# A change to a kernel

A Trainium2 kernel in raw Bass for eight cores. Each change is traced through the code before it is run; then its result is given, and at the end why.

## The inputs

From the reference program:

~~~python
D_MODEL = 2048
BATCH = 2
SEQ = 4096
DEPTH = 1
N_MEM = 256
ATT_HEAD_DIM = 128
ATT_WIDTH = D_MODEL // 2
ATT_HEADS = ATT_WIDTH // ATT_HEAD_DIM
MOBA_BLOCK = 256
MOBA_TOPK = 3
Q_CHUNK = 64
SGU_WIDTH = D_MODEL // 2
SGU_CHUNK = 128
SGU_GROUP_DIM = 128
SGU_GROUPS = SGU_WIDTH // SGU_GROUP_DIM
MEM_HEADS = 4
MEM_WIDTH = D_MODEL // 2
MEM_HEAD_DIM = MEM_WIDTH // MEM_HEADS
N_BRANCH = 3
DN_ALPHA = (2 * DEPTH) ** 0.25
DN_BETA = (8 * DEPTH) ** -0.25
LN_EPS = 1e-5
IN_WIDTHS = (ATT_WIDTH, ATT_WIDTH, ATT_WIDTH, ATT_WIDTH,
             SGU_WIDTH, SGU_WIDTH, SGU_WIDTH,
             MEM_WIDTH, MEM_WIDTH,
             N_BRANCH * D_MODEL)
def setup_inputs(seed: int = 0) -> dict:
    key = jax.random.key(seed)
    ks = jax.random.split(key, 32)
    def nrm(k, shape, fan_in, scale=1.0):
        return jax.random.normal(k, shape, jnp.float32) * (scale * fan_in ** -0.5)
    in_scales = (1.0, 1.0, DN_BETA, 1.0, DN_BETA, DN_BETA, 1.0, 1.0, 1.0, 1.0)
    w_in = jnp.concatenate([nrm(ks[10 + i], (D_MODEL, w), D_MODEL, sc)
                            for i, (w, sc) in enumerate(zip(IN_WIDTHS, in_scales))], axis=1)
    return {
        'x': jax.random.normal(ks[0], (BATCH, SEQ, D_MODEL), jnp.float32),
        'mem': jax.random.normal(ks[1], (BATCH, N_MEM, D_MODEL), jnp.float32),
        'w_in': w_in,
        'w_mem_k': nrm(ks[2], (D_MODEL, MEM_WIDTH), D_MODEL),
        'w_mem_v': nrm(ks[3], (D_MODEL, MEM_WIDTH), D_MODEL, DN_BETA),
        'w_s': nrm(ks[4], (SGU_GROUPS, SGU_CHUNK, SGU_CHUNK), SGU_CHUNK),
        'b_s': 1.0 + 0.1 * jax.random.normal(ks[5], (SGU_GROUPS, SGU_CHUNK), jnp.float32),
        'ln_v_g': 1.0 + 0.02 * jax.random.normal(ks[6], (SGU_WIDTH,), jnp.float32),
        'ln_v_b': 0.02 * jax.random.normal(ks[7], (SGU_WIDTH,), jnp.float32),
        'w_branch_attn': nrm(ks[8], (ATT_WIDTH, D_MODEL), ATT_WIDTH, DN_BETA),
        'w_branch_sgu': nrm(ks[9], (SGU_WIDTH, D_MODEL), SGU_WIDTH, DN_BETA),
        'w_branch_mem': nrm(ks[20], (MEM_WIDTH, D_MODEL), MEM_WIDTH, DN_BETA),
        'w_out': nrm(ks[21], (D_MODEL, D_MODEL), D_MODEL, DN_BETA),
        'ln_g': 1.0 + 0.02 * jax.random.normal(ks[22], (D_MODEL,), jnp.float32),
        'ln_b': 0.02 * jax.random.normal(ks[23], (D_MODEL,), jnp.float32),
    }
~~~

## The kernel

This version passes the check below. Parts that the changes do not touch are left out, as marked.

~~~python
import concourse.bass as bass
import concourse.mybir as mybir
import numpy as np
from contextlib import ExitStack
from concourse.bass_utils import run_bass_kernel_spmd
F32 = mybir.dt.float32
BF16 = mybir.dt.bfloat16
AF = mybir.ActivationFunctionType
ALU = mybir.AluOpType
AX = mybir.AxisListType
BIGM = 1.0e4
SCALE_A = 128.0 ** -0.5
SCALE_C = 256.0 ** -0.5
DN_ALPHA = 2.0 ** 0.25
LN_EPS = 1e-5
KB = 1024
class Sem:
    def __init__(self, handle, name, counts):
        self.handle, self.name, self.n = handle, name, 0
        self.known = counts.get(name)
        self.now = {}
    def up(self, *event, by=1):
        self.n += by
        self.now[event] = self.n
        return by
    def value(self, event):
        return self.known[event] if self.known is not None else 0
class Engine:
    def __init__(self, h):
        self.h, self.past = h, {}
    def wait_ge(self, sem, *event):
        v = sem.value(event)
        if v > self.past.get(sem.name, 0):
            self.h.wait_ge(sem.handle, v)
            self.past[sem.name] = v
class Banks:
    def __init__(self, known):
        self.known, self.now, self.emptied, self.turn = known, {}, {}, {}
    def take(self, pe, ring, tile, *emptied_by):
        i = self.turn.get(ring, 0)
        self.turn[ring] = i + 1
        bank = ring[i % len(ring)]
        for sem, *event in self.emptied.get(bank, ()):
            pe.wait_ge(sem, *event)
        self.emptied[bank] = emptied_by
        self.now[tile] = bank
        return bank
    def of(self, *tile):
        return self.known[tile] if self.known else 0
# ... lines 50 to 65 left out
UNITS = attention_units()
NU = len(UNITS)
LAST = {half: max(i for i, u in enumerate(UNITS) if u[0] == half) for half in range(2)}
FIRST = {half: min(i for i, u in enumerate(UNITS) if u[0] == half) for half in range(2)}
LAG = 4
def k_pos(g, r):
    return g if r == 0 else 8 + 3 * g + r - 1
def build(counts, places):
    nc = bass.Bass("TRN2", target_bir_lowering=False)
    di = lambda name, shape: nc.dram_tensor(name, shape, F32, kind="ExternalInput").ap()
# ... lines 76 to 96 left out
    out_d = nc.dram_tensor("out", [8, 128, 2048], F32, kind="ExternalOutput").ap()
    kT_d = nc.dram_tensor("kT_scr", [8, 128, 4096], BF16).ap()
    v_d = nc.dram_tensor("v_scr", [8, 128, 32, 128], BF16).ap()
    sel_d = nc.dram_tensor("sel_scr", [8, 128, 128], BF16).ap()
    den_d = nc.dram_tensor("den_scr", [8, 2, 4, 512], F32).ap()
    rec_d = nc.dram_tensor("rec_scr", [8, 2, 512], F32).ap()
    with ExitStack() as st:
        sbt = lambda name, shape, dt: st.enter_context(nc.sbuf_tensor(name, shape, dt))
        sems = []
        def sem(name):
            s = Sem(st.enter_context(nc.semaphore(name)), name, counts)
            sems.append(s)
            return s
        banks = Banks(places)
        R_XT = sbt("R_XT", [128, 16 * KB], BF16)
        R_Y = sbt("R_Y", [128, 24 * KB], BF16)
        R_MG = sbt("R_MG", [128, 16 * KB], BF16)
        R_P = sbt("R_P", [128, 42 * KB], BF16)
# ... lines 115 to 132 left out
        PS = [st.enter_context(nc.psum_tensor("ps%d" % i, [128, 512], F32)) for i in range(8)]
        def P(kb, n, dt=BF16):
            o = int(kb * 512)
            return R_P[:, o:o + n] if dt == BF16 else R_P[:, o:o + 2 * n].bitcast(F32)
        xT = R_XT[:, :].rearrange("p (k t) -> p k t", k=16)
        Y = R_Y[:, :].rearrange("p (c t) -> p c t", c=24)
# ... lines 139 to 146 left out
        trilf = P(80, 128, F32)
        kso = [P(32 + 2 * i, 1024) for i in range(4)]
        vso = P(40, 8192).rearrange("p (h t d) -> p h t d", h=8, t=8)
        xc = [P(12 * i, 6144).rearrange("p (k t) -> p k t", k=16) for i in range(2)]
        kst = [P(32 + 6 * i, 3072).rearrange("p (h t) -> p h t", h=8) for i in range(2)]
        vst = [P(44 + 6 * i, 3072).rearrange("p (h t d) -> p h t d", h=8, t=3) for i in range(2)]
        memT = P(24, 4096).rearrange("p (k m) -> p k m", k=16)
        m_w = [1024 - 128 * g for g in range(8)]
        m_off = [2 * sum(m_w[:g]) for g in range(8)]
        mask = P(0, 9216)
        bsb = P(24, 1024, F32)
        mvt = [otmp[:, 128 * i:128 * i + 128].bitcast(BF16) for i in range(2)]
        pT = [P(32 + i, 512) for i in range(8)]
        gu, szg = P(40, 1024), P(42, 1024)
        sz = [P(44 + 2 * i, 1024) for i in range(2)]
        sm = P(48, 128, F32).rearrange("p (t n) -> p t n", t=8)
        sel = P(48.5, 128, F32).rearrange("p (t n) -> p t n", t=8)
        top8 = P(49, 64, F32).rearrange("p (t e) -> p t e", t=8)
        selb, selT = P(49.25, 128), P(49.5, 128)
        mtmp = P(50, 512, F32)
        dsb = [P(52 + 2 * i, 512, F32) for i in range(2)]
        qT = [P(56 + 2 * i, 1024) for i in range(2)]
        kt_sb = [R_MG[:, i * 4096:(i + 1) * 4096] for i in range(2)]
        vh_sb = [R_MG[:, 8192 + i * 4096:8192 + (i + 1) * 4096].rearrange("p (n d) -> p n d", n=32) for i in range(2)]
        mkT = P(76, 2048).rearrange("p (c m) -> p c m", c=8)
        mvv = P(80, 2048).rearrange("p (t c) -> p t c", t=2)
        qc = [P(kb, 2048).rearrange("p (c t) -> p c t", c=2) for kb in (40, 4)]
        szc = [P(8 + 4 * i, 2048).rearrange("p (c t) -> p c t", c=2) for i in range(2)]
        gate = [P(16 + 4 * i, 1024, F32) for i in range(3)]
        wbr_sb = [[P(44 + 6 * p + 2 * br, 1024).rearrange("p (k n) -> p k n", k=8) for br in range(3)] for p in range(2)]
        m0, m1 = rden[:], otmp[:]
        wo_at = [[P(0, 8192), P(28, 8192), P(72, 6144), R_XT[:, 0:8192]][q].rearrange("p (k n) -> p k n", n=512) for q in range(4)]
        wo_end = P(56, 2048).rearrange("p (k n) -> p k n", n=512)
        wo_kc = lambda q, kc: wo_end[:, kc - 12, :] if q == 2 and kc >= 12 else wo_at[q][:, kc, :]
        rr = [R_XT[:, 8192 + i * 4096:12288 + i * 4096].bitcast(F32) for i in range(2)]
        rr += [R_Y[:, i * 4096:(i + 1) * 4096].bitcast(F32) for i in range(4)]
        lng_b, lnb_b = R_Y[:, 16384:20480].bitcast(F32), R_Y[:, 20480:24576].bitcast(F32)
        l_ident, l_tri, l_trilf, l_wst, l_bs, l_memT = [sem("l_" + n) for n in "ident tri trilf wst bs memT".split()]
        l_past, l_addc, l_lnvg, l_lnvb, l_lng, l_lnb = [sem("l_" + n) for n in "past addc lnvg lnvb lng lnb".split()]
        l_xo = [sem("l_xo%d" % i) for i in range(9)]
        l_vg = [[sem("l_vg%d%d" % (half, i)) for i in range(9 - half)] for half in range(2)]
        l_wk = [sem("l_wk%d" % i) for i in range(8)]
        l_va = [[sem("l_va%d%d" % (i, j)) for j in range(2)] for i in range(2)]
        l_xc = [sem("l_xc%d" % i) for i in range(2)]
        l_ws = [sem("l_ws%d" % i) for i in range(4)]
        l_kt = [sem("l_kt%d" % i) for i in range(2)]
        l_vh = [sem("l_vh%d" % i) for i in range(2)]
        l_mask = [sem("l_mask%d" % g) for g in range(8)]
        l_wbr = [[sem("l_wbr%d%d" % (p, br)) for br in range(3)] for p in range(2)]
        l_wo = [[sem("l_wo%d%d" % (q, j)) for j in range(2)] for q in range(4)]
        l_den = [sem("l_den%d" % i) for i in range(2)]
        l_rec = [sem("l_rec%d" % i) for i in range(2)]
        l_rr = [sem("l_rr%d" % i) for i in range(6)]
        st_ko = [sem("st_ko%d" % i) for i in range(4)]
        st_vo = [sem("st_vo%d" % i) for i in range(2)]
        st_k = [sem("st_k%d" % i) for i in range(2)]
        st_v = [[sem("st_v%d%d" % (i, j)) for j in range(2)] for i in range(2)]
        st_sel = sem("st_sel")
        st_den = [sem("st_den%d" % i) for i in range(2)]
        st_rec = [sem("st_rec%d" % i) for i in range(2)]
        st_out = [[sem("st_out%d%d" % (i, j)) for j in range(4 if i == 1 else 2)] for i in range(6)]
        pe_kv, pe_proj, pe_att, pe_mix, pe_mem, pe_br, pe_o = [sem("pe_" + n) for n in "kv proj att mix mem br o".split()]
        act_kv, act_proj, act_exp, act_ln, act_mem, act_vg = [sem("act_" + n) for n in "kv proj exp ln mem vg".split()]
        dve_c, dve_kv, dve_sel, dve_msk, dve_fin, dve_ln, dve_mix, dve_mem, dve_mrg, dve_o, dve_vg = [
            sem("dve_" + n) for n in "c kv sel msk fin ln mix mem mrg o vg".split()]
        W = []
        for c in range(8):
            W += [("q", 0, wA[0])] * (c == 7) + [("mk", c, wmk[c]), ("mv", c, wmv[c])]
        W += [("z", 0, wA[24]), ("zg", 0, wA[48]), ("u", 0, wA[32])]
        for h in range(1, 8):
            W += [("q", h, wA[h]), ("zg", h, wA[48 + h]), ("u", h, wA[32 + h]), ("z", h, wA[24 + h])]
        for c in range(4):
            W += [("qc", 2 * c + i, wA[56 + 2 * c + i]) for i in range(2)] + [("zc", 2 * c + i, wA[64 + 2 * c + i]) for i in range(2)]
        for fc in range(16):
            W += [("g%d" % br, fc, wA[72 + br * 16 + fc]) for br in range(3)]
        slot_of, before_of, last_of = {}, {}, {}
        for i, (n, c, _) in enumerate(W):
            sl = i % 4 if i < 62 else (i - 62) % 3
            slot_of[n, c], before_of[n, c], last_of[sl] = sl, last_of.get(sl), (n, c)
        KV_ON_ACT = lambda t, half: (t + half) % 2 == 0
        PIECES = [[slice(w * j, w * j + w) for j in range(2048 // w)] for w in [1024] * 7 + [512]]
        O_ORDER = [(tt, q) for tt in range(2) for q in range(3)] + [(0, 3), (1, 3)] + [(tt, q) for tt in range(2, 8) for q in range(4)]
        ALL8, SCORES, SIDE, PAIR = tuple(range(8)), (4, 5, 6, 7), (4, 5, 6, 7, 3), (6, 7)
        def pool_program(h):
            e = Engine(h)
            def load_vg(half, i, k0, k1):
                s = l_vg[half][i]
                h.dma_start(out=wB[:, half, k0:k1, :], in_=wBvg[half][:, k0:k1, :]).then_inc(s.handle, s.up(by=16))
            for kc in range(2):
                h.dma_start(out=xT[:, kc:kc + 1, :], in_=xo[0][:, kc:kc + 1, :]).then_inc(l_xo[kc].handle, l_xo[kc].up(by=16))
                load_vg(0, kc, kc, kc + 1)
            load_vg(1, 0, 0, 2)
            for i in range(1, 8):
                h.dma_start(out=xT[:, 2 * i:2 * i + 2, :], in_=xo[i]).then_inc(l_xo[i + 1].handle, l_xo[i + 1].up(by=16))
                load_vg(0, i + 1, 2 * i, 2 * i + 2)
                load_vg(1, i, 2 * i, 2 * i + 2)
            e.wait_ge(l_vg[1][6])
            for hd in range(8):
                if hd == 2:
                    e.wait_ge(l_vg[1][7])
                h.dma_start(out=wk_sb[hd], in_=wA[8 + hd]).then_inc(l_wk[hd].handle, l_wk[hd].up(by=16))
            for half in range(2):
                e.wait_ge(pe_proj, "vg", 3, 7, half)
                for j in range(2):
                    ks = slice(8 * j, 8 * j + 8)
                    s = l_va[half][j]
                    h.dma_start(out=wB[:, half, ks, :], in_=wBva[half][:, ks, :]).then_inc(s.handle, s.up(by=16))
            h.dma_start(out=identb[:], in_=ident_d).then_inc(l_ident.handle, l_ident.up(by=16))
            h.dma_start(out=trib[:], in_=tril_d).then_inc(l_tri.handle, l_tri.up(by=16))
            source = {(n, c): src for n, c, src in W}
            def stream(*names):
                for name, c in names:
                    if before_of[name, c]:
                        e.wait_ge(pe_proj, *before_of[name, c], 1)
                    s = l_ws[slot_of[name, c]]
                    h.dma_start(out=ws[slot_of[name, c]], in_=source[name, c]).then_inc(s.handle, s.up(name, c, by=16))
            e.wait_ge(dve_ln, "vn", 7)
            for g in range(8):
                if g >= 2:
                    e.wait_ge(pe_kv, "v", g - 2, 2, 1)
                h.dma_start(out=xc[g % 2], in_=xc_d[g]).then_inc(l_xc[g % 2].handle, l_xc[g % 2].up(g, by=16))
                if g == 0:
                    h.dma_start(out=memT, in_=memTl).then_inc(l_memT.handle, l_memT.up(by=16))
                if g >= 1:
                    stream(("mk", g - 1), ("mv", g - 1))
            stream(("q", 0), ("mk", 7), ("mv", 7), ("z", 0), ("zg", 0), ("u", 0))
            for hd in range(1, 8):
                stream(("q", hd), ("zg", hd), ("u", hd), ("z", hd))
            def load_wbr(fc):
                for br in range(3):
                    if fc >= 2:
                        e.wait_ge(pe_br, fc - 2, 1, br)
                    s = l_wbr[fc % 2][br]
                    h.dma_start(out=wbr_sb[fc % 2][br], in_=wbr[br, fc]).then_inc(s.handle, s.up(fc, by=16))
            def load_wo(q):
                for j in range(2):
                    s = l_wo[q][j]
                    cut = 12 if q == 2 else 8
                    if j == 0:
                        h.dma_start(out=wo_at[q][:, 0:cut, :], in_=wo[q][:, 0:cut, :]).then_inc(s.handle, s.up(by=16))
                    elif q == 2:
                        h.dma_start(out=wo_end, in_=wo[q][:, 12:16, :]).then_inc(s.handle, s.up(by=16))
                    else:
                        h.dma_start(out=wo_at[q][:, 8:16, :], in_=wo[q][:, 8:16, :]).then_inc(s.handle, s.up(by=16))
            for c in range(4):
                stream(("qc", 2 * c), ("qc", 2 * c + 1), ("zc", 2 * c), ("zc", 2 * c + 1))
                if c == 1:
                    e.wait_ge(dve_fin, 7, 1, "y")
                    e.wait_ge(pe_att, "pv", 7, NU // 4 - 1)
                    load_wbr(0)
                    load_wbr(1)
            stream(("g0", 0), ("g1", 0), ("g2", 0))
            for fc in range(1, 16):
                stream(("g0", fc), ("g1", fc), ("g2", fc))
                if fc + 1 < 16:
                    load_wbr(fc + 1)
                if fc in (3, 6, 9):
                    e.wait_ge(pe_mem, "pv", 3, 1, 1)
                    e.wait_ge(dve_mem, 3, 1, "y1")
                    load_wo(fc // 3 - 1)
            e.wait_ge(pe_proj, "g2", 15, 1)
            load_wo(3)
        def sp_program(h):
            e = Engine(h)
            e.wait_ge(l_vg[1][7])
            h.dma_start(out=past_s[:], in_=past_d.rearrange("p (t n) -> p t n", t=8)).then_inc(l_past.handle, l_past.up(by=16))
            h.dma_start(out=addc[:], in_=addc_d.rearrange("p (t n) -> p t n", t=8)).then_inc(l_addc.handle, l_addc.up(by=16))
            h.dma_start(out=lnvg_b, in_=lnvg_d.partition_broadcast(128)).then_inc(l_lnvg.handle, l_lnvg.up(by=16))
            h.dma_start(out=lnvb_b, in_=lnvb_d.partition_broadcast(128)).then_inc(l_lnvb.handle, l_lnvb.up(by=16))
            h.dma_start(out=wst, in_=wsT_d).then_inc(l_wst.handle, l_wst.up(by=16))
            h.dma_start(out=trilf, in_=tril_d).then_inc(l_trilf.handle, l_trilf.up(by=16))
            for hd in range(8):
                e.wait_ge(act_kv, "ko", hd)
                e.wait_ge(dve_kv, "ko", hd)
                h.dma_start(out=kT_d[hd][:, 0:1024], in_=kso[hd % 4]).then_inc(st_ko[hd % 4].handle, st_ko[hd % 4].up(hd, by=16))
            for half in range(2):
                e.wait_ge(act_kv, "vo", 6 if half == 0 else 7, half)
                e.wait_ge(dve_kv, "vo", 7 if half == 0 else 6, half)
                h.dma_start(out=v_d[4 * half:4 * half + 4, :, 0:8, :].rearrange("h p n d -> p h n d"), in_=vso[:, 4 * half:4 * half + 4]).then_inc(
                    st_vo[half].handle, st_vo[half].up(by=16))
            for g in range(8):
                e.wait_ge(act_kv, "k", g, 6)
                e.wait_ge(dve_kv, "k", g, 7)
                p0 = 1024 + 384 * g
                h.dma_start(out=kT_d[:, :, p0:p0 + 384].rearrange("h d t -> d h t"), in_=kst[g % 2]).then_inc(st_k[g % 2].handle, st_k[g % 2].up(g, by=16))
                for half in range(2):
                    e.wait_ge(act_kv, "v", g, 2 if half == 0 else 1, half)
                    e.wait_ge(dve_kv, "v", g, 1 if half == 0 else 2, half)
                    n0 = 8 + 3 * g
                    s = st_v[g % 2][half]
                    h.dma_start(out=v_d[4 * half:4 * half + 4, :, n0:n0 + 3, :].rearrange("h p n d -> p h n d"), in_=vst[g % 2][:, 4 * half:4 * half + 4]).then_inc(
                        s.handle, s.up(g, by=16))
                    if g == 7 and half == 0:
                        store_sel(h, e, 0)
            def load_kt(hd):
                h.dma_start(out=kt_sb[hd % 2], in_=kT_d[hd]).then_inc(l_kt[hd % 2].handle, l_kt[hd % 2].up(hd, by=16))
            def load_vh(hd):
                h.dma_start(out=vh_sb[hd % 2], in_=v_d[hd]).then_inc(l_vh[hd % 2].handle, l_vh[hd % 2].up(hd, by=16))
            def load_mask(hd, g):
                if hd >= 1:
                    e.wait_ge(dve_msk, hd - 1, max(i for i, u in enumerate(UNITS) if any(k[0] == g for k, _, _ in u[2])))
                e.wait_ge(st_sel, hd)
                src = sel_d[hd].rearrange("(n t) q -> n (t q)", t=8)[2 * g:2 * g + 2, 128 * g:1024].partition_broadcast(128)
                dst = mask[:, m_off[g]:m_off[g] + 2 * m_w[g]].rearrange("p (a w) -> p a w", a=2)
                h.dma_start(out=dst, in_=src).then_inc(l_mask[g].handle, l_mask[g].up(hd, by=16))
            for i in range(4):
                e.wait_ge(st_ko[i], 4 + i)
            e.wait_ge(st_k[0], 6)
            e.wait_ge(st_k[1], 7)
            e.wait_ge(pe_proj, "mv", 7, 1)
            h.dma_start(out=bsb, in_=bs_d.partition_broadcast(128)).then_inc(l_bs.handle, l_bs.up(by=16))
            e.wait_ge(pe_kv, "v", 7, 2, 0)
            load_kt(0)
            for g in range(3):
                load_mask(0, g)
            e.wait_ge(pe_kv, "v", 7, 2, 1)
            for half in range(2):
                e.wait_ge(st_vo[half])
                for p in range(2):
                    e.wait_ge(st_v[p][half], 6 + p)
            load_vh(0)
            for g in range(3, 8):
                load_mask(0, g)
            def turn_sums(hd, half):
                e.wait_ge(dve_fin, hd, half, "d")
                s = st_den[half]
                h.dma_start(out=den_d[hd, half], in_=dsb[half][0:128:32, :]).then_inc(s.handle, s.up(hd, by=16))
                e.wait_ge(s, hd)
                h.dma_start(out=dq[:, half], in_=den_d[hd, half].rearrange("j (p q) -> p j q", q=16)).then_inc(l_den[half].handle, l_den[half].up(hd, by=16))
            def hand_round(hd, half):
                e.wait_ge(dve_fin, hd, half, "r")
                s = st_rec[half]
                h.dma_start(out=rec_d[hd, half:half + 1].rearrange("o (p q) -> (o p) q", q=16), in_=rq[:, half, 1]).then_inc(s.handle, s.up(hd, by=16))
                e.wait_ge(s, hd)
                h.dma_start(out=dsb[half], in_=rec_d[hd, half].partition_broadcast(128)).then_inc(
                    l_rec[half].handle, l_rec[half].up(hd, by=16))
            for hd in range(8):
                nxt = hd + 1
                turn_sums(hd, 0)
                if nxt < 8:
                    if hd >= 1:
                        e.wait_ge(pe_att, "pv", hd - 1, NU // 4 - 1)
                    load_kt(nxt)
                    load_vh(nxt)
                hand_round(hd, 0)
                turn_sums(hd, 1)
                if nxt < 8:
                    store_sel(h, e, nxt)
                    for g in range(3):
                        load_mask(nxt, g)
                hand_round(hd, 1)
                if nxt < 8:
                    for g in range(3, 8):
                        load_mask(nxt, g)
            e.wait_ge(pe_proj, "g2", 15, 1)
            for tt in range(6):
                if tt == 2:
                    for br in range(3):
                        e.wait_ge(pe_br, 15, 1, br)
                h.dma_start(out=rr[tt], in_=xown[tt]).then_inc(l_rr[tt].handle, l_rr[tt].up(tt, by=16))
                if tt == 2:
                    h.dma_start(out=lng_b, in_=lng_d.partition_broadcast(128)).then_inc(l_lng.handle, l_lng.up(by=16))
                    h.dma_start(out=lnb_b, in_=lnb_d.partition_broadcast(128)).then_inc(l_lnb.handle, l_lnb.up(by=16))
            for tt in range(8):
                sl = tt % 6
                for j, cs in enumerate(PIECES[tt]):
                    e.wait_ge(dve_o, "y", tt, j)
                    s = st_out[sl][j]
                    h.dma_start(out=out_d[tt][:, cs], in_=rr[sl][:, cs]).then_inc(s.handle, s.up(tt, by=16))
                if tt < 2:
                    for j in range(len(PIECES[tt])):
                        e.wait_ge(st_out[sl][j], tt)
                    h.dma_start(out=rr[sl], in_=xown[tt + 6]).then_inc(l_rr[sl].handle, l_rr[sl].up(tt + 6, by=16))
            for tt in range(2, 8):
                for j in range(len(PIECES[tt])):
                    e.wait_ge(st_out[tt % 6][j], tt)
        def store_sel(h, e, hd):
            e.wait_ge(dve_sel, hd, "selT")
            h.dma_start(out=sel_d[hd], in_=selT).then_inc(st_sel.handle, st_sel.up(hd, by=16))
        def pe_program(h):
            e = Engine(h)
            def vg_bank(four, tt, half):
                who = (act_vg, tt, half) if four == 0 else (dve_vg, four, tt, half)
                return banks.take(e, ALL8, ("vg", four, tt, half), who)
            for four in range(4):
                for i in (2 * four, 2 * four + 1):
                    for ks in ([(0,), (1,)] if i == 0 else [(2 * i, 2 * i + 1)]):
                        n = ks[0] if i == 0 else i + 1
                        e.wait_ge(l_xo[n])
                        e.wait_ge(l_vg[0][n])
                        for tt in range(8):
                            if ks[0] == 4 * four:
                                vg_bank(four, tt, 0)
                            for kc in ks:
                                m = h.matmul(PS[tt][:, :], lhsT=xT[:, kc, tt * 128:(tt + 1) * 128], rhs=wB[:, 0, kc, :], start=kc == 4 * four, stop=kc == 4 * four + 3)
                            if ks[-1] == 4 * four + 3:
                                m.then_inc(pe_proj.handle, pe_proj.up("vg", four, tt, 0))
                for i in (2 * four, 2 * four + 1):
                    e.wait_ge(l_vg[1][i])
                for tt in range(8):
                    vg_bank(four, tt, 1)
                    for kc in range(4 * four, 4 * four + 4):
                        m = h.matmul(PS[tt][:, :], lhsT=xT[:, kc, tt * 128:(tt + 1) * 128], rhs=wB[:, 1, kc, :], start=kc == 4 * four, stop=kc == 4 * four + 3)
                    m.then_inc(pe_proj.handle, pe_proj.up("vg", four, tt, 1))
            for hd in range(8):
                e.wait_ge(l_wk[hd])
                for half in range(2):
                    who = act_kv if half == 0 else dve_kv
                    b = banks.take(e, ALL8, ("ko", hd, half), (who, "ko", hd), (dve_kv, "kor", hd, half))
                    for kc in range(16):
                        i = h.matmul(PS[b][:, :], lhsT=wk_sb[hd][:, kc, :], rhs=xT[:, kc, half * 512:(half + 1) * 512], start=kc == 0, stop=kc == 15)
                    i.then_inc(pe_kv.handle, pe_kv.up("ko", hd, half))
            for half in range(2):
                for tt in range(8):
                    who = act_kv if KV_ON_ACT(tt, half) else dve_kv
                    b = banks.take(e, ALL8, ("vo", tt, half), (who, "vo", tt, half))
                    for kc in range(16):
                        e.wait_ge(l_va[half][kc // 8])
                        i = h.matmul(PS[b][:, :], lhsT=xT[:, kc, tt * 128:(tt + 1) * 128], rhs=wB[:, half, kc, :], start=kc == 0, stop=kc == 15)
                    i.then_inc(pe_kv.handle, pe_kv.up("vo", tt, half))
            bank_of = {}
            def proj(ring, name, c, half, ks=range(16)):
                sl = slot_of[name, c]
                if ks[0] == 0:
                    e.wait_ge(l_ws[sl], name, c)
                    if name in ("q", "qc"):
                        who = (act_kv if half == 0 else dve_kv, name, c, half)
                    else:
                        who = (act_proj, name, c, half)
                    bank_of[name] = banks.take(e, ring, (name, c, half), who)
                for kc in ks:
                    i = h.matmul(PS[bank_of[name]][:, :], lhsT=ws[sl][:, kc, :], rhs=xT[:, kc, half * 512:(half + 1) * 512], start=kc == 0, stop=kc == 15)
                if ks[-1] == 15:
                    i.then_inc(pe_proj.handle, pe_proj.up(name, c, half))
            def block_scores(ring, hd):
                e.wait_ge(act_kv, "q", hd, 0)
                e.wait_ge(dve_kv, "q", hd, 1)
                e.wait_ge(dve_kv, "kmb")
                b = banks.take(e, ring, ("sb", hd), (dve_sel, hd, "sm"))
                for tt in range(8):
                    i = h.matmul(PS[b][:, tt * 16:(tt + 1) * 16], lhsT=qT[hd % 2][:, tt * 128:(tt + 1) * 128], rhs=kmb[:, hd, :], start=True, stop=True)
                i.then_inc(pe_att.handle, pe_att.up("sb", hd))
            def transpose_sel(ring, hd):
                e.wait_ge(l_ident)
                e.wait_ge(dve_sel, hd, "selb")
                b = banks.take(e, ring, ("selT", hd), (dve_sel, hd, "selT"))
                h.transpose(out=PS[b][:, 0:64].bitcast(BF16), in_=selb, identity=identb[:]).then_inc(pe_att.handle, pe_att.up("selT", hd))
            def mix(ring, g):
                for hb in range(2):
                    e.wait_ge(dve_ln, "vn", 7)
                    e.wait_ge(dve_c, "wcb")
                    b = banks.take(e, ring, ("mix", g, hb), (dve_mix, g, hb, "b"))
                    for t4 in range(4):
                        tt = hb * 4 + t4
                        i = h.matmul(PS[b][:, t4 * 128:(t4 + 1) * 128], lhsT=Y[:, 8 + g, tt * 128:(tt + 1) * 128], rhs=wcb[:, g, :], start=True, stop=True)
                    i.then_inc(pe_mix.handle, pe_mix.up(g, hb))
            for g in range(8):
                if g == 7:
                    proj(ALL8, "q", 0, 0)
                    proj(ALL8, "q", 0, 1)
                e.wait_ge(l_xc[g % 2], g)
                for hd in range(8):
                    who = (act_kv if hd % 2 == 0 else dve_kv, "k", g, hd)
                    b = banks.take(e, ALL8, ("k", g, hd), who, (dve_kv, "kr", g, hd))
                    for kc in range(16):
                        i = h.matmul(PS[b][:, 0:384], lhsT=wk_sb[hd][:, kc, :], rhs=xc[g % 2][:, kc, :], start=kc == 0, stop=kc == 15)
                    i.then_inc(pe_kv.handle, pe_kv.up("k", g, hd))
                e.wait_ge(l_memT)
                for name in ("mk", "mv"):
                    sl = slot_of[name, g]
                    e.wait_ge(l_ws[sl], name, g)
                    b = banks.take(e, ALL8, (name, g), (act_mem, name, g))
                    for kc in range(16):
                        i = h.matmul(PS[b][:, 0:256], lhsT=ws[sl][:, kc, :], rhs=memT[:, kc, :], start=kc == 0, stop=kc == 15)
                    i.then_inc(pe_proj.handle, pe_proj.up(name, g, 1))
                for half in range(2):
                    for t in range(3):
                        who = act_kv if KV_ON_ACT(t, half) else dve_kv
                        b = banks.take(e, ALL8, ("v", g, t, half), (who, "v", g, t, half))
                        for kc in range(16):
                            i = h.matmul(PS[b][:, :], lhsT=xc[g % 2][:, kc, t * 128:(t + 1) * 128], rhs=wB[:, half, kc, :], start=kc == 0, stop=kc == 15)
                        i.then_inc(pe_kv.handle, pe_kv.up("v", g, t, half))
                        if (t, half) == (0, 0):
                            turn_mv(h, e, g)
# ... lines 531 to 541 left out
            def score(hd, ui):
                e.wait_ge(l_kt[hd % 2], hd)
                b = banks.take(e, SCORES, ("s", hd, ui), (act_exp, hd, ui))
                c = 0
                for (g, r), x0, x1 in UNITS[ui][2]:
                    k = k_pos(g, r) * 128
                    i = h.matmul(PS[b][:, c:c + x1 - x0], lhsT=kt_sb[hd % 2][:, k:k + 128], rhs=qT[hd % 2][:, x0:x1], start=True, stop=True)
                    c += x1 - x0
                i.then_inc(pe_att.handle, pe_att.up("s", hd, ui))
            def pv(hd, ui):
                half, g, parts = UNITS[ui]
                e.wait_ge(l_vh[hd % 2], hd)
                if ui == FIRST[half]:
                    banks.take(e, (half,), ("o", hd, half), (dve_fin, hd, half, "o"))
                e.wait_ge(dve_msk, hd, ui)
                first, last = ui == FIRST[half], ui == LAST[half]
                p, base = pT[(hd * NU + ui) % 8], 512 * half
                c = 0
                for n, ((kg, r), x0, x1) in enumerate(parts):
                    end = last and n == len(parts) - 1
                    h.matmul(PS[half][:, x0 - base:x1 - base], lhsT=vh_sb[hd % 2][:, k_pos(kg, r), :], rhs=p[:, c:c + x1 - x0], start=first and n == 0, stop=end)
# ... lines 563 to 565 left out
            def sums(hd, four):
                half = UNITS[4 * four][0]
                first, last, base = 4 * four == FIRST[half], 4 * four + 3 == LAST[half], 512 * half
                if first:
                    banks.take(e, (2,), ("d", hd, half), (dve_fin, hd, half, "d"))
                for n in range(4):
                    for j in range(4):
                        _, g, parts = UNITS[4 * four + j]
                        if g is None and n == 0:
                            x0, x1, c = base, base + 512, 0
# ... lines 576 to 608 left out
            def score_c(hc, half, mt):
                for dc in range(2):
                    e.wait_ge(act_kv, "qc", 2 * hc + dc, 0)
                    e.wait_ge(dve_kv, "qc", 2 * hc + dc, 1)
                e.wait_ge(act_mem, "mk", 7)
                b = banks.take(e, SIDE, ("sc", hc, half, mt), (act_mem, hc, half, mt))
                for dc in range(2):
                    i = h.matmul(PS[b][:, :], lhsT=mkT[:, 2 * hc + dc, mt * 128:(mt + 1) * 128], rhs=qc[hc % 2][:, dc, half * 512:(half + 1) * 512], start=dc == 0, stop=dc == 1)
                i.then_inc(pe_mem.handle, pe_mem.up("s", hc, half, mt))
            def pv_c(hc, half, mt):
                e.wait_ge(dve_mem, "mv", 7)
                e.wait_ge(act_mem, hc, half, mt)
                if mt == 0:
                    for dc in range(2):
                        banks.take(e, (dc,), ("oc", hc, half, dc), (dve_mem, hc, half, "o%d" % dc))
                    banks.take(e, (2,), ("dc", hc, half), (dve_mem, hc, half, "r"))
                p = pT[hc * 4 % 8 + half * 2 + mt]
                for dc in range(2):
                    h.matmul(PS[dc][:, :], lhsT=mvv[:, mt, (2 * hc + dc) * 128:(2 * hc + dc + 1) * 128], rhs=p, start=mt == 0, stop=mt == 1)
                i = h.matmul(PS[2][:, :], lhsT=onesb[:], rhs=p, start=mt == 0, stop=mt == 1)
                i.then_inc(pe_mem.handle, pe_mem.up("pv", hc, half, mt))
# ... lines 630 to 665 left out
        def turn_mv(h, e, c):
            e.wait_ge(act_mem, "mv", c)
            b = banks.take(e, ALL8, ("mvT", c), (dve_mem, "mv", c))
            turned = PS[b][:, 0:128].bitcast(BF16)
            for mt in range(2):
                e.wait_ge(l_ident)
                i = h.transpose(out=turned[:, mt * 128:(mt + 1) * 128], in_=mvt[c % 2][:, mt * 128:(mt + 1) * 128], identity=identb[:])
            i.then_inc(pe_mem.handle, pe_mem.up("mvT", c))
        def act_program(h):
# ... lines 675 to 686 left out
            for hd in range(8):
                if hd >= 4:
                    e.wait_ge(st_ko[hd % 4], hd - 4)
                e.wait_ge(pe_kv, "ko", hd, 0)
                h.copy(out=kso[hd % 4][:, 0:512], in_=PS[banks.of("ko", hd, 0)][:, :]).then_inc(act_kv.handle, act_kv.up("ko", hd))
                if hd == 0:
                    e.wait_ge(dve_ln, "mv")
                    h.activation(out=rstd[:], in_=mvs[:, :, 1], func=AF.Sqrt, bias=LN_EPS, scale=1.0).then_inc(act_ln.handle, act_ln.up("v"))
            for half in range(2):
                for tt in range(8):
                    if KV_ON_ACT(tt, half):
                        e.wait_ge(pe_kv, "vo", tt, half)
                        h.copy(out=vso[:, 4 * half:4 * half + 4, tt, :], in_=PS[banks.of("vo", tt, half)][:, :].rearrange("p (a b) -> p a b", a=4)).then_inc(
                            act_kv.handle, act_kv.up("vo", tt, half))
            def q_in(hd):
                if hd >= 2:
                    e.wait_ge(pe_att, "s", hd - 2, NU - 1)
                e.wait_ge(pe_proj, "q", hd, 0)
                h.copy(out=qT[hd % 2][:, 0:512], in_=PS[banks.of("q", hd, 0)][:, :]).then_inc(act_kv.handle, act_kv.up("q", hd, 0))
            def gated(name, c, dst, func):
                for half in range(2):
                    e.wait_ge(pe_proj, name, c, half)
                    h.activation(out=dst[:, half * 512:(half + 1) * 512], in_=PS[banks.of(name, c, half)][:, :], func=func).then_inc(
                        act_proj.handle, act_proj.up(name, c, half))
            for g in range(8):
# ... lines 712 to 718 left out
                for hd in range(0, 8, 2):
                    if g >= 2:
                        e.wait_ge(st_k[g % 2], g - 2)
                    e.wait_ge(pe_kv, "k", g, hd)
                    h.copy(out=kst[g % 2][:, hd, :], in_=PS[banks.of("k", g, hd)][:, 0:384]).then_inc(act_kv.handle, act_kv.up("k", g, hd))
                e.wait_ge(dve_c, "wcb")
# ... lines 725 to 730 left out
                for half in range(2):
                    for t in range(3):
                        if KV_ON_ACT(t, half):
                            if g >= 2:
                                e.wait_ge(st_v[g % 2][half], g - 2)
                            e.wait_ge(pe_kv, "v", g, t, half)
                            h.copy(out=vst[g % 2][:, 4 * half:4 * half + 4, t, :], in_=PS[banks.of("v", g, t, half)][:, :].rearrange("p (a b) -> p a b", a=4)).then_inc(
                                act_kv.handle, act_kv.up("v", g, t, half))
# ... lines 739 to 745 left out
            def qc_in(c):
                hc = c // 2
                if hc >= 2:
                    e.wait_ge(pe_mem, "s", hc - 2, 1, 1)
                elif hc == 0:
                    e.wait_ge(dve_mix, 7, 1, "y")
                e.wait_ge(pe_proj, "qc", c, 0)
                h.copy(out=qc[hc % 2][:, c % 2, 0:512], in_=PS[banks.of("qc", c, 0)][:, :]).then_inc(act_kv.handle, act_kv.up("qc", c, 0))
            for hd in range(8):
                nxt = hd + 1
                for ui, (half, g, parts) in enumerate(UNITS):
                    w = sum(x1 - x0 for _, x0, x1 in parts)
                    k = hd * NU + ui
# ... lines 759 to 775 left out
            def zc_in(c):
                hc = c // 2
                if hc >= 2:
                    e.wait_ge(dve_mem, hc - 2, 1, "y1")
                gated("zc", c, szc[hc % 2][:, c % 2, :], AF.Silu)
            def exp_c(hc, half, mt):
                k = hc * 4 + half * 2 + mt
                if k >= 8:
                    e.wait_ge(pe_mem, "pv", hc - 2, half, mt)
                else:
                    e.wait_ge(pe_att, "pv", 7, NU // 4 - 1)
                e.wait_ge(pe_mem, "s", hc, half, mt)
                h.activation(out=pT[k % 8], in_=PS[banks.of("sc", hc, half, mt)][:, :], func=AF.Exp, scale=SCALE_C).then_inc(
                    act_mem.handle, act_mem.up(hc, half, mt))
            def gate_in(br, fc, half):
                if fc >= 1:
                    e.wait_ge(dve_mrg, fc - 1, half, "m%d" % br)
                e.wait_ge(pe_proj, "g%d" % br, fc, half)
                h.activation(out=gate[br][:, half * 512:(half + 1) * 512], in_=PS[banks.of("g%d" % br, fc, half)][:, :], func=AF.Sigmoid).then_inc(
                    act_proj.handle, act_proj.up("g%d" % br, fc, half))
# ... lines 796 to 829 left out
        def dve_program(h):
# ... lines 831 to 871 left out
            for hd in range(8):
                for half in range(2):
                    ps = PS[banks.of("ko", hd, half)]
                    e.wait_ge(pe_kv, "ko", hd, half)
                    if half == 1:
                        if hd >= 4:
# ... lines 878 to 884 left out
            for half in range(2):
                for tt in range(8):
                    if not KV_ON_ACT(tt, half):
                        e.wait_ge(pe_kv, "vo", tt, half)
                        h.tensor_copy(out=vso[:, 4 * half:4 * half + 4, tt, :], in_=PS[banks.of("vo", tt, half)][:, :].rearrange("p (a b) -> p a b", a=4)).then_inc(
                            dve_kv.handle, dve_kv.up("vo", tt, half))
            def q_in(hd):
                if hd >= 2:
                    e.wait_ge(pe_att, "s", hd - 2, NU - 1)
                e.wait_ge(pe_proj, "q", hd, 1)
                h.tensor_copy(out=qT[hd % 2][:, 512:1024], in_=PS[banks.of("q", hd, 1)][:, :]).then_inc(dve_kv.handle, dve_kv.up("q", hd, 1))
            def select(hd):
                past_scores(hd)
                three_best(hd)
                seen_blocks(hd)
            def past_scores(hd):
                up = lambda what: dve_sel.up(hd, what)
                e.wait_ge(pe_att, "sb", hd)
                if hd >= 1:
                    e.wait_ge(dve_sel, hd - 1, "selT")
                else:
                    for half in range(2):
                        e.wait_ge(st_v[0][half], 6)
                h.tensor_tensor(out=sm, in0=PS[banks.of("sb", hd)][:, 0:128].rearrange("p (t n) -> p t n", t=8), in1=past_s[:], op=ALU.mult).then_inc(dve_sel.handle, up("sm"))
                e.wait_ge(dve_sel, hd, "sm")
                e.wait_ge(dve_c, "pm1")
                h.tensor_tensor(out=sm, in0=sm, in1=pm1[:], op=ALU.add).then_inc(dve_sel.handle, up("sm1"))
            def three_best(hd):
                up = lambda what: dve_sel.up(hd, what)
                e.wait_ge(dve_sel, hd, "sm1")
                for tt in range(8):
                    h.max(out=top8[:, tt, :], in_=sm[:, tt, :]).then_inc(dve_sel.handle, up(("top", tt)))
                e.wait_ge(dve_sel, hd, ("top", 7))
                h.tensor_tensor(out=sel, in0=sm, in1=top8[:, :, 2:3].broadcast_to([128, 8, 16]), op=ALU.is_ge).then_inc(dve_sel.handle, up("ge"))
            def seen_blocks(hd):
                up = lambda what: dve_sel.up(hd, what)
                e.wait_ge(dve_sel, hd, "ge")
                h.tensor_tensor(out=sel, in0=sel, in1=past_s[:], op=ALU.mult).then_inc(dve_sel.handle, up("sel"))
                e.wait_ge(dve_sel, hd, "sel")
                if hd >= 1:
                    e.wait_ge(pe_att, "selT", hd - 1)
                e.wait_ge(l_addc)
                h.tensor_tensor(out=selb.rearrange("p (n t) -> p t n", n=16), in0=sel, in1=addc[:], op=ALU.add).then_inc(dve_sel.handle, up("selb"))
            def turned_sel(hd):
                if hd >= 1:
                    e.wait_ge(st_sel, hd - 1)
                e.wait_ge(pe_att, "selT", hd)
                h.tensor_copy(out=selT, in_=PS[banks.of("selT", hd)][:, 0:64].bitcast(BF16)).then_inc(dve_sel.handle, dve_sel.up(hd, "selT"))
            def memory_v(c):
                e.wait_ge(pe_mem, "mvT", c)
                h.tensor_copy(out=mvv[:, :, c * 128:(c + 1) * 128], in_=PS[banks.of("mvT", c)][:, 0:128].bitcast(BF16).rearrange("p (a b) -> p a b", a=2)).then_inc(
                    dve_mem.handle, dve_mem.up("mv", c))
            for g in range(8):
# ... lines 938 to 944 left out
                for hd in range(8):
                    ps = PS[banks.of("k", g, hd)]
                    e.wait_ge(pe_kv, "k", g, hd)
                    if hd % 2 == 1:
                        if g >= 2:
# ... lines 950 to 960 left out
                for half in range(2):
                    for t in range(3):
# ... lines 963 to 966 left out
                        if not KV_ON_ACT(t, half):
                            if g >= 2:
                                e.wait_ge(st_v[g % 2][half], g - 2)
                            e.wait_ge(pe_kv, "v", g, t, half)
                            h.tensor_copy(out=vst[g % 2][:, 4 * half:4 * half + 4, t, :], in_=PS[banks.of("v", g, t, half)][:, :].rearrange("p (a b) -> p a b", a=4)).then_inc(
                                dve_kv.handle, dve_kv.up("v", g, t, half))
# ... lines 973 to 995 left out
            def seen(hd, ui):
                half, g, parts = UNITS[ui]
                p = pT[(hd * NU + ui) % 8]
                e.wait_ge(act_exp, hd, ui)
                if g is None:
                    e.wait_ge(l_tri)
                    v = p.rearrange("p (a b) -> p a b", a=4)
                    h.tensor_tensor(out=v, in0=v, in1=trib[:].unsqueeze(1).broadcast_to([128, 4, 128]), op=ALU.mult).then_inc(dve_msk.handle, dve_msk.up(hd, ui))
                    return
                e.wait_ge(l_mask[g], hd)
                c = 0
                for n, ((kg, r), x0, x1) in enumerate(parts):
                    w, o = x1 - x0, m_off[g] + (m_w[g] if r >= 2 else 0) + x0 - 128 * g
                    two = r == 2 and len(parts) > 1
                    if r == 3 and len(parts) > 1:
                        continue
                    if two:
                        v = p[:, c:c + 2 * w].rearrange("p (a b) -> p a b", a=2)
                        m = mask[:, o:o + w].unsqueeze(1).broadcast_to([128, 2, w])
                    else:
                        v, m = p[:, c:c + w], mask[:, o:o + w]
                    c += 2 * w if two else w
                    end = c == sum(b - a for _, a, b in parts)
                    h.tensor_tensor(out=v, in0=v, in1=m, op=ALU.mult).then_inc(dve_msk.handle, dve_msk.up(hd, ui) if end else dve_msk.up(hd, ui, n))
            def take_sums(hd, half):
                e.wait_ge(pe_att, "pv", hd, LAST[half] // 4)
                if hd >= 1:
                    e.wait_ge(dve_fin, hd - 1, half, "o")
                h.tensor_copy(out=dsb[half], in_=PS[2][:, :]).then_inc(dve_fin.handle, dve_fin.up(hd, half, "d"))
            def invert_sums(hd, half):
                if hd >= 1:
                    e.wait_ge(st_rec[half], hd - 1)
                e.wait_ge(l_den[half], hd)
                h.reduce_sum(out=rq[:, half, 0], in_=dq[:, half].rearrange("p j q -> p q j"), axis=AX.X).then_inc(dve_fin.handle, dve_fin.up(hd, half, "q"))
                e.wait_ge(dve_fin, hd, half, "q")
                h.reciprocal(out=rq[:, half, 1], in_=rq[:, half, 0]).then_inc(dve_fin.handle, dve_fin.up(hd, half, "r"))
            def finish(hd, half):
                cs = slice(half * 512, half * 512 + 512)
                e.wait_ge(pe_att, "pv", hd, LAST[half] // 4)
                e.wait_ge(l_rec[half], hd)
                if half == 1:
                    e.wait_ge(dve_fin, hd, 0, "y")
                elif hd >= 1:
                    e.wait_ge(dve_fin, hd - 1, 1, "y")
                h.tensor_tensor(out=otmp[:], in0=PS[half][:, :], in1=dsb[half], op=ALU.mult).then_inc(dve_fin.handle, dve_fin.up(hd, half, "o"))
                e.wait_ge(dve_fin, hd, half, "o")
                e.wait_ge(act_proj, "z", hd, 1)
                h.tensor_tensor(out=Y[:, hd, cs], in0=otmp[:], in1=sz[hd % 2][:, cs], op=ALU.mult).then_inc(dve_fin.handle, dve_fin.up(hd, half, "y"))
            def qc_in(c):
                hc = c // 2
                if hc >= 2:
                    e.wait_ge(pe_mem, "s", hc - 2, 1, 1)
                elif hc == 0:
                    e.wait_ge(dve_mix, 7, 1, "y")
                e.wait_ge(pe_proj, "qc", c, 1)
                h.tensor_copy(out=qc[hc % 2][:, c % 2, 512:1024], in_=PS[banks.of("qc", c, 1)][:, :]).then_inc(dve_kv.handle, dve_kv.up("qc", c, 1))
# ... lines 1052 to 1128 left out
            for tt, q in O_ORDER:
# ... lines 1130 to 1142 left out
                e.wait_ge(l_lng)
                for j, cs in enumerate(PIECES[tt]):
                    h.scalar_tensor_tensor(out=r[:, cs], in0=r[:, cs], scalar=mvs[:, tt, 0:1], in1=lng_b[:, cs], op0=ALU.subtract, op1=ALU.mult).then_inc(
                        dve_o.handle, dve_o.up("g", tt, j))
# ... lines 1147 to 1149 left out
                e.wait_ge(l_lnb)
                for j, cs in enumerate(PIECES[tt]):
                    h.scalar_tensor_tensor(out=r[:, cs], in0=r[:, cs], scalar=rstd[:, tt:tt + 1], in1=lnb_b[:, cs], op0=ALU.mult, op1=ALU.add).then_inc(
                        dve_o.handle, dve_o.up("y", tt, j))
        with nc.Block() as block:
            @block.sync
            def _(h):
                sp_program(h)
            @block.scalar
            def _(h):
                act_program(h)
            @block.vector
            def _(h):
                dve_program(h)
            @block.gpsimd
            def _(h):
                pool_program(h)
            @block.tensor
            def _(h):
                pe_program(h)
        return nc, {s.name: s.now for s in sems}, banks.now
def build_program():
    _, counts, places = build({}, {})
    return build(counts, places)[0]
def _core_rows(c):
    b, j = c // 4, c % 4
    own = [512 * g + 128 * j for g in range(8)]
    rest = [[512 * g + 128 * t for t in (j ^ 1, 2 - 2 * (j // 2), 3 - 2 * (j // 2))] for g in range(8)]
    return b, own, rest
_CONST = {}
def _consts():
    if _CONST:
        return _CONST
    s = np.arange(128)[:, None]
    t = np.arange(128)[None, :]
    _CONST.update(ident=np.eye(128, dtype=np.float32), tril=(s <= t).astype(np.float32))
    return _CONST
def _lay_A(w):
    K, C = w.shape
    return np.ascontiguousarray(w.reshape(K // 128, 128, C // 128, 128).transpose(2, 1, 0, 3))
def _lay_B(w):
    K, C = w.shape
    return np.ascontiguousarray(w.reshape(K // 128, 128, C // 512, 512).transpose(2, 1, 0, 3))
# ... lines 1193 to 1232 left out
_NC = []
def kernel(**inputs):
# ... lines 1235 to 1240 left out
    for c in range(8):
        b, own, _ = _core_rows(c)
        o = np.asarray(res.results[c]["out"]).reshape(8, 128, 2048)
        for t, r in enumerate(own):
            out[b, r:r + 128] = o[t]
    return out
~~~

## The check

Each version is built for the chip and then run in the instruction-level simulator with its race detector on. The run must end, and the outputs must be finite and agree with the reference within bounds. A version can fail by a data race, a semaphore race, a deadlock, NaN or inf, wrong values, a read of memory that it has not written, or a refusal by the build. The simulator fills memory that was never written with NaN and refuses most reads of bytes that still belong to an earlier tile.

## Change 1, to the kernel above

~~~diff
--- before.py
+++ after.py
@@ -269,9 +269,24 @@
                     h.dma_start(out=memT, in_=memTl).then_inc(l_memT.handle, l_memT.up(by=16))
                 if g >= 1:
                     stream(("mk", g - 1), ("mv", g - 1))
+            def load_mask(hd, g):
+                if hd >= 1:
+                    e.wait_ge(dve_msk, hd - 1, max(i for i, u in enumerate(UNITS) if any(k[0] == g for k, _, _ in u[2])))
+                e.wait_ge(st_sel, hd)
+                src = sel_d[hd].rearrange("(n t) q -> n (t q)", t=8)[2 * g:2 * g + 2, 128 * g:1024].partition_broadcast(128)
+                dst = mask[:, m_off[g]:m_off[g] + 2 * m_w[g]].rearrange("p (a w) -> p a w", a=2)
+                h.dma_start(out=dst, in_=src).then_inc(l_mask[g].handle, l_mask[g].up(hd, by=16))
             stream(("q", 0), ("mk", 7), ("mv", 7), ("z", 0), ("zg", 0), ("u", 0))
+            e.wait_ge(pe_kv, "v", 7, 2, 0)
+            for g in range(3):
+                load_mask(0, g)
+            e.wait_ge(pe_kv, "v", 7, 2, 1)
+            for g in range(3, 8):
+                load_mask(0, g)
             for hd in range(1, 8):
                 stream(("q", hd), ("zg", hd), ("u", hd), ("z", hd))
+                for g in range(8):
+                    load_mask(hd, g)
             def load_wbr(fc):
                 for br in range(3):
                     if fc >= 2:
@@ -342,13 +357,6 @@
                 h.dma_start(out=kt_sb[hd % 2], in_=kT_d[hd]).then_inc(l_kt[hd % 2].handle, l_kt[hd % 2].up(hd, by=16))
             def load_vh(hd):
                 h.dma_start(out=vh_sb[hd % 2], in_=v_d[hd]).then_inc(l_vh[hd % 2].handle, l_vh[hd % 2].up(hd, by=16))
-            def load_mask(hd, g):
-                if hd >= 1:
-                    e.wait_ge(dve_msk, hd - 1, max(i for i, u in enumerate(UNITS) if any(k[0] == g for k, _, _ in u[2])))
-                e.wait_ge(st_sel, hd)
-                src = sel_d[hd].rearrange("(n t) q -> n (t q)", t=8)[2 * g:2 * g + 2, 128 * g:1024].partition_broadcast(128)
-                dst = mask[:, m_off[g]:m_off[g] + 2 * m_w[g]].rearrange("p (a w) -> p a w", a=2)
-                h.dma_start(out=dst, in_=src).then_inc(l_mask[g].handle, l_mask[g].up(hd, by=16))
             for i in range(4):
                 e.wait_ge(st_ko[i], 4 + i)
             e.wait_ge(st_k[0], 6)
@@ -357,16 +365,12 @@
             h.dma_start(out=bsb, in_=bs_d.partition_broadcast(128)).then_inc(l_bs.handle, l_bs.up(by=16))
             e.wait_ge(pe_kv, "v", 7, 2, 0)
             load_kt(0)
-            for g in range(3):
-                load_mask(0, g)
             e.wait_ge(pe_kv, "v", 7, 2, 1)
             for half in range(2):
                 e.wait_ge(st_vo[half])
                 for p in range(2):
                     e.wait_ge(st_v[p][half], 6 + p)
             load_vh(0)
-            for g in range(3, 8):
-                load_mask(0, g)
             def turn_sums(hd, half):
                 e.wait_ge(dve_fin, hd, half, "d")
                 s = st_den[half]
@@ -392,12 +396,7 @@
                 turn_sums(hd, 1)
                 if nxt < 8:
                     store_sel(h, e, nxt)
-                    for g in range(3):
-                        load_mask(nxt, g)
                 hand_round(hd, 1)
-                if nxt < 8:
-                    for g in range(3, 8):
-                        load_mask(nxt, g)
             e.wait_ge(pe_proj, "g2", 15, 1)
             for tt in range(6):
                 if tt == 2:
~~~

### Trace

1. Hunks, in order.
   - Hunk 1 defines `load_mask` in `pool_program`. It issues masks for head 0 after `("u", 0)`, and masks for heads 1 to 7 after each head's four weight streams. It touches `mask`, `sel_d`, `l_mask`, `st_sel`, `dve_msk` and `pe_kv`.
   - Hunk 2 deletes the definition from `sp_program`.
   - Hunk 3 deletes the head-0 calls on SP.
   - Hunk 4 deletes the later-head calls on SP.

2. Names and operands. `mask`, `m_off`, `m_w`, `sel_d` and `UNITS` belong to `build` or the module, so the Pool closure reaches them. Source and destination are both BF16. For g=0 each partition gets two runs of 1024 elements; for g=7, two runs of 128. A plain DRAM-to-SBUF copy with a broadcast source is legal there: the Trainium skill's DMA page lists plain DMAs issued from GpSimd and says a source may repeat.

3. Does head 0 overwrite live `xc`? `m_off` is 0, 2048, 3840, 5376, 6656, 7680, 8448, 8960, and the end is 9216. Masks 0 to 2 end at 5376, inside `xc[0]` (0 to 6144), last read by PE for group 6. `e.wait_ge(pe_kv, "v", 7, 2, 0)` follows all of group 6. Masks 3 to 7 may reach `xc[1]`, and `e.wait_ge(pe_kv, "v", 7, 2, 1)` covers its last reader. Both waits now stand on Pool too.

4. Is `sel_d` written first? SP issues `store_sel(h, e, 0)` at g=7, half 0, and Pool has `e.wait_ge(st_sel, hd)` for 16. Head 1 needs 32, head 7 needs 128. Store hd+1 needs `selT` rewritten, and `turned_sel` waits `st_sel, hd - 1` before that write, so increments of two stores cannot mix.

5. Mask reuse and `l_mask`. At hd=1, g=0, Pool waits for the last `dve_msk` event of head 0 using group 0, then increments `l_mask[0]` from 16 to 32. DVE's `e.wait_ge(l_mask[g], hd)` precedes each such read. Head 4 needs 80 and head 7 needs 128, with the same guard. One increment is outstanding per semaphore.

6. Waits lost from SP: `st_sel` and `dve_msk`. `load_kt(nxt)` and `load_vh(nxt)` keep `pe_att, "pv", hd - 1`; the dsb transfers keep `dve_fin`, `st_den` and `st_rec`. The final selection store is awaited by Pool for head 7.

7. Order inherited through `l_mask` by DVE. Masks 3 to 7 of head 0 formerly followed SP's waits on `st_vo` and `st_v`. `seen` writes `pT` at 32 to 40 KB; its score passed `l_kt`, issued after the `st_ko` and `st_k` waits. `dsb` is written after `pv`, which passed `l_vh`, issued after all `st_v`. `sm` has its own `st_v` waits. `mtmp` at 50 KB lies under `vst[1]`; its first write in `mixed` is left out, so its ordering cannot be judged.

8. Can Pool block head-0 work? Before the masks it streams z0, zg0 and u0, whose slots wait on mv6, q0 and mk7. These come no later than group 7. Mask 0 then waits on group 7's V, which needs none of q1 onward. It closes.

9. Can later heads form a cycle? W index 20 is q1, 23 is z1, 24 is q2. Pool now holds q2 until masks 1 are issued. Those need `st_sel` at 32, and SP stores that only after `turn_sums(0, 1)`, hence after head 0's last `pv`. ACT's `nxt = hd + 1` and W's order put q1, zg1, u1, z1 in head 0, and these are streamed beforehand. For hd=4, masks 4 need head 3's sums, while q5 is behind them. For hd=7, qc0 is behind masks 7, which need head 6's sums.

10. Is q(hd+2) projected before head hd's last `pv`? `LAG = 4` and the running index in `pT[(hd * NU + ui) % 8]` allow scores of head hd+1 to precede that `pv`. If a projection of q(hd+2) sat there, PE would wait on `l_ws`, Pool on `st_sel`, SP on `dve_fin`, and DVE on PE: a deadlock. The PE interleaving is in the lines left out after `sums`, so this placement is not shown.

11. End of reuse. `load_wo(0)` overwrites 0 to 16 KB after `dve_mem, 3, 1, "y1"`, behind the last `seen` on DVE. The queue move changes nothing there.

12. Weighing: no printed line yields a race, stale read or illegal operand. The riskiest new access is the head-0 mask write over `xc`, closed by the two `pe_kv` waits. The principal doubt is a hang through q(hd+2) held behind `st_sel`, then the unseen `mtmp` ordering. On the printed lines the forecast leans narrowly to a pass.

Verdict before the run: it passes the check (chance of passing: 54 in 100).

### Result

The version passed the check. It also gave the right result on a Trainium2 chip.

## Why change 1 passed

A near version failed with a data race:

~~~text
RaceCondition: Single-core race (core 0)
WRITE(R_P) without proper synchronization with prior op READ(R_P) which is PE instruction #2842, but this WRITE is only synchronized with PE instructions through #2841. The current op is SDMA packets on SWDGE queue 0 (qPoolDynamic) engines 0,1,2,3,4,5,6,7,8,9,10,11,12,13,14,15 (#72 on engine 0).
Prior Instruction I-8206 :  PE Matmult out=[dt.float32@ps2_set:[[512, 128], [1, 512]]] in=[dt.bfloat16@R_MG_set+8192:[[16384, 128], [1, 512]], dt.bfloat16@R_P_set+6272:[[43008, 128], [1, 128]]] start_tensor_calc=True stop_tensor_calc=False tile_size=(128, 128) tile_position=(0, 0) 
[cut]
~~~

From that version to this one:

~~~diff
--- before.py
+++ after.py
@@ -279,5 +279,8 @@
             stream(("q", 0), ("mk", 7), ("mv", 7), ("z", 0), ("zg", 0), ("u", 0))
             e.wait_ge(pe_kv, "v", 7, 2, 0)
-            for g in range(8):
+            for g in range(3):
+                load_mask(0, g)
+            e.wait_ge(pe_kv, "v", 7, 2, 1)
+            for g in range(3, 8):
                 load_mask(0, g)
             for hd in range(1, 8):
~~~

The riskiest access is the head-0 mask write over `xc[1]`. `mask` starts at element 0 of `R_P`, and `xc[1]` starts at 6144. Masks 0 to 2 end at 5376, so they touch only `xc[0]`, while mask 3 covers 5376 to 6656 and crosses into `xc[1]`. Half 1 of group 7 still reads `xc[1]` after `e.wait_ge(pe_kv, "v", 7, 2, 0)` is met. The second Pool wait, `e.wait_ge(pe_kv, "v", 7, 2, 1)`, holds masks 3 to 7 until the last such matmul is done. The Trainium skill states that matmuls complete in program order, so that one count covers the earlier ones too.

The near version issued all eight masks after the first wait. Its message names a read at `R_P_set+6272` with `R_MG_set+8192`. 6272 is 6144 + 128, so this is likely the first matmul of `("v", 7, 1, 1)`. The DMA is not named; mask 3 is the likely writer, since only it contains 6272. Synchronization reached #2841, beyond half 0, likely through the `st_sel` chain; the transpose's place on PE is left out.

The rule that a write needs an order after an earlier read comes from the message; the line supplying it comes from the code. On SP the same two waits protected these masks before the move.

The trace in hindsight. Step 3 decided it: it split the masks by the `xc` buffer they reach and closed each group with its own `pe_kv` wait. The slot predecessors in step 8 and the W indices in step 9 recount correctly. Two doubts rested on left-out lines: the place of q(hd+2) among head hd's matmuls in step 10, and the first write of `mtmp` in step 7. The pass shows no deadlock and no reported race from either in the simulator; the chip run gave the right result.

To carry over. When DMA loads into reused memory move to another engine's queue, work out which earlier buffer each load overlaps and check that the wait for that buffer's last reader moved with it, ahead of the first overlapping load.
